# A change to a kernel

A Trainium2 kernel in raw Bass. Each change is traced through the code before it is run; then its result is given, and at the end why.

## The inputs

From the reference program:

~~~python
D_MODEL = 1024
BATCH = 1
SEQ = 512
DEPTH = 1
POOL_WINDOWS = (2, 4, 8, 16)
POOL_GROUPS = len(POOL_WINDOWS)
POOL_WIDTH = D_MODEL // 2
POOL_GW = POOL_WIDTH // POOL_GROUPS
N_HEADS = 16
HEAD_DIM = 64
N_KV_GROUPS = 2
HPG = N_HEADS // N_KV_GROUPS
NSA_WIDTH = N_HEADS * HEAD_DIM
KV_WIDTH = N_KV_GROUPS * HEAD_DIM
CMP_LEN = 32
CMP_STRIDE = 16
CMP_HIDDEN = 256
SEL_BLOCK = 64
N_SEL = 16
WINDOW = 512
Q_BLOCK = 64
SEL_BONUS = 1e4
NEG_INF = -1e30
ROPE_THETA = 10000.0
D_FF = 4 * D_MODEL
RMS_EPS = 1e-6
IN_SIZES = (POOL_WIDTH, NSA_WIDTH, KV_WIDTH, KV_WIDTH, KV_WIDTH, KV_WIDTH, KV_WIDTH, KV_WIDTH, 3 * N_HEADS, 2 * D_MODEL)
N_IN = sum(IN_SIZES)
IN_SPLITS = tuple(int(v) for v in np.cumsum(IN_SIZES)[:-1])
N_FOX_HEADS = 8
N_SB_HEADS = 8
FOX_WIDTH = N_FOX_HEADS * HEAD_DIM
SB_WIDTH = N_SB_HEADS * HEAD_DIM
N_GROUPS = 4
EXPERTS_PER_GROUP = 4
N_EXPERTS = N_GROUPS * EXPERTS_PER_GROUP
TOP_K_EXPERTS = 2
D_FF_EXPERT = D_MODEL // 2
Q_BLOCK_2 = 128
N_MOD = 6
def setup_inputs(seed=0):
    out = dict(first_inputs(seed))
    for name, value in second_inputs(seed + 1).items():
        if name != "x":
            out[name + "_2"] = value
    return out
def setup_inputs(seed=0):
    import zlib
    import numpy as np
    out = dict(_drawn_inputs(seed))
    spreads = {}
    factors = {'pe_k': 8.0,
     'pe_v': 2.815,
     'ada_b_2': 3.143,
     'norm1_g_2': 8.0,
     'b_forget_2': 8.0,
     'norm2_g_2': 4.841,
     'router_group_b_2': 64.0,
     'router_expert_b_2': 8.0,
     'final_g_2': 7.649}
    for name, (base, spread) in spreads.items():
        noise = np.random.default_rng([zlib.crc32(name.encode()), seed]).standard_normal(out[name].shape)
        drawn = base * np.exp(spread * noise) if base else spread * noise
        out[name] = jnp.asarray(drawn.astype(out[name].dtype))
    for name, factor in factors.items():
        out[name] = (out[name] * factor).astype(out[name].dtype)
    return out
~~~

## The kernel

This version passes the check below. Parts that the changes do not touch are left out, as marked.

~~~python
from contextlib import ExitStack
import numpy as np
import concourse.bass as bass
from concourse import mybir
F32 = mybir.dt.float32
F32R = mybir.dt.float32r
BF16 = mybir.dt.bfloat16
I32 = mybir.dt.int32
U32 = mybir.dt.uint32
ALU = mybir.AluOpType
ACT = mybir.ActivationFunctionType
AX = mybir.AxisListType.X
S = 512
D = 1024
# ... lines 15 to 32 left out
    def up(self, *keys):
        self.n += self.step
        for k in keys:
            self.at[k] = self.n
        return self.sem, self.step
# ... lines 38 to 59 left out
        self.ring, self.last = {}, [None] * 8
    def take(self, key, banks):
        self.ring[banks] = self.ring.get(banks, 0) + 1
        i = banks[self.ring[banks] % len(banks)]
        self.bank[key], self.prev[key] = i, self.last[i]
        self.last[i] = key
        return self.aps[i]
# ... lines 67 to 98 left out
    for name, us in (("w2_qa", (0, 1, 2, 3)), ("w2_ka", (0, 1, 2, 3)), ("w2_qb", (0,)),
                     ("w2_va", (0, 1, 2, 3)), ("w2_qb", (1, 2, 3)), ("w2_kb", (0, 1, 2, 3)), ("w2_ga", (0,)),
                     ("w2_vb", (0, 1, 2, 3)), ("w2_ga", (1, 2, 3))):
# ... lines 102 to 108 left out
    for u0, u1 in ((0, 16), (16, NUNIT)):
# ... lines 110 to 122 left out
def build_program(nc, t, ctx):
    def sb(name, shape, dt=F32):
        return ctx.enter_context(nc.sbuf_tensor(name, shape, dt))
    def mark(name, step=1):
        m = Mark(ctx.enter_context(nc.semaphore(name)), step)
        marks.append(m)
        return m
    marks = []
    RS = sb("RS", [128, NSPL, 2, 1024], F32R)
    RH = sb("RH", [128, 2, 8, S], F32R)
# ... lines 133 to 138 left out
    PB = sb("PB", [128, 2, 1280])
    TB = sb("TB", [128, 3, 1280])
# ... lines 141 to 143 left out
    TMP = sb("TMP", [128, 4, S])
    identf = sb("identf", [128, 128])
    rotT = sb("rotT", [128, 128])
    onesf = sb("onesf", [128, 128])
    sltm = sb("sltm", [128, 128])
    identb = sb("identb", [128, 128], BF16)
    maskb = sb("maskb", [128, 128], BF16)
    maskt = sb("maskt", [128, 128], BF16)
    trib = sb("trib", [128, 128], BF16)
    onesb = sb("onesb", [128, 128], BF16)
    vecs = sb("vecs", [128, 64])
    modt = sb("modt", [128, 48])
    gsc = sb("gsc", [128, 32])
    small = sb("small", [128, 64])
    RT = sb("RT", [128, 704])
    PE2 = sb("PE2", [128, 32])
    KCZ = sb("KCZ", [128, 4, 32])
    VBK = sb("VBK", [128, 4, 128])
    stat = sb("stat", [128, 3, 4, 4])
    MB = sb("MB", [128, 80], BF16)
    POS = sb("POS", [128, 8], U32)
    SRC = sb("SRC", [128, 16], U32)
# ... lines 166 to 172 stand in the diff
    A = mark("act_done")
    LOV = mark("dve_weights_lo")
    V = mark("dve_done")
    LOP = mark("pool_weights_lo")
    G = mark("pool_done")
    XL = [mark(f"x_landed{i}", 16) for i in range(4)]
    LD = {n: mark(f"landed_{n}", 16) for n in (
        "vecs", "onesf", "identf", "rotT", "tab", "sltm", "maskb", "maskz", "maskt", "pe2", "mcb", "cw2",
        "ctb", "wp", "ict", "mod", "modt", "adab", "nf", "fb0", "fb1", "fb2", "fb3", "rw", "rk", "io", "src", "none", "g2r", "g2b", "gfb", "shr", "shb")}
    NONE = mark("slot_table_cleared", 16)
    ZERO = mark("last_unit_rows_cleared", 16)
    LAST = [mark(f"all_rows_landed{i}", 16) for i in range(4)]
    AGAIN = mark("out_stored_again", 16)
    SCAT = mark("slot_table_written", 16)
# ... lines 187 to 192 stand in the diff
    GAT = [mark(f"token_rows_landed{i}", 16) for i in range(4)]
    OUT = mark("out_stored", 16)
    plan, moe0, always = make_plan(t)
    IDX = {(name, u): n for n, (name, u, _) in enumerate(plan)}
# ... lines 197 to 204 left out
    before = [sum(p[0] not in ring_of for p in plan[:n]) for n in range(moe0 + 1)]
    wide = [NWIDE - 1, NWIDE - 2] + list(range(NRAW, NRAW + 7)) + [(before[moe0] + i) % NRAW for i in range(NRAW)]
    wide += [NRAW + 8, NRAW + 9, NRAW + 7, NRAW + 10, NRAW + 11]
    LANDED = [mark(f"raw_landed{i}", 16) for i in range(len(raws))]
    slot, raw_prev, held = {}, {}, {}
    spl, spl_prev, sheld, lo_by = {}, {}, {}, {}
    for n, (name, u, kind) in enumerate(plan):
# ... lines 212 to 255 left out
    def lo_half(eng, n, mark):
        s = spl[n]
        eng.wait_ge(*HI(n))
        if n == GATES:
            r, h = (a.rearrange("p (k c) -> p k c", c=128) for a in (raws[slot[n]], RS[:, s, 0, :]))
            eng.tensor_tensor(h[:, :, 64:112], r[:, :, 0:48], hif(h[:, :, 0:48]), ALU.subtract).then_inc(*mark.up(n))
            return
        eng.tensor_tensor(RS[:, s, 1, :], raws[slot[n]], hif(RS[:, s, 0, :]), ALU.subtract).then_inc(*mark.up(n))
# ... lines 264 to 274 left out
    RST, GTS = RT[:, 0:512], RT[:, 512:704]
# ... lines 276 to 297 left out
    UU, UA, UB, UC = PB[:, 0, 0:512], PB[:, 0, 512:1024], PB[:, 1, 0:512], PB[:, 1, 512:1024]
# ... lines 299 to 310 left out
    RW, RK, IO = flat(VBK[:, :, :])[:, 0:256], flat(KCZ[:, :, :])[:, 0:96], flat(VBK[:, :, :])[:, 256:384]
    SUM4 = RK[:, 64:84]
# ... lines 313 to 317 left out
    PICK = [[TMP[:, j, 128 * i:128 * i + 128] for i in range(4)] for j in (0, 3)]
    XIN1 = flat(VV[:, :, :])
    HROWS = [PB[:, 0, 0:1024], PB[:, 1, 0:1024], TB[:, 0, 0:1024], TB[:, 1, 0:1024]]
    XIN, YOUT = [PB[:, 0, 0:1024], PB[:, 1, 0:1024]], [TB[:, 0, 0:1024], TB[:, 1, 0:1024]]
# ... lines 322 to 328 stand in the diff
          [PB[:, 0, 0:1024], PB[:, 1, 0:1024]], [TB[:, 0, 0:1024], TB[:, 1, 0:1024]]]
    down14 = [raws[slot[IDX["w_down", (14, c)]]] for c in range(4)]
    OB = [down14[0:2], [flat(TMP[:, 0:2, :]), flat(TMP[:, 2:4, :])], down14[2:4], [PB[:, 0, 0:1024], PB[:, 1, 0:1024]]]
# ... lines 332 to 334 left out
    RB = (0, 1, 2, 3, 4, 5, 6)
    RG, at = {}, 0
    for name, w in (("gm", 4), ("gh", 16), ("gm2", 4), ("em", 64), ("es", 16), ("m1", 4), ("o1", 16), ("m1b", 4),
                    ("e2", 16), ("m2", 4), ("o2", 16), ("m2b", 4), ("o12", 16), ("oe0", 64), ("oe1", 64), ("rank", 80), ("xe", 16),
                    ("xa", 16), ("xi", 16), ("base", 16), ("vl", 64), ("pos", 8), ("ej", 8), ("cj", 112), ("mm", 64), ("gx", 16),
                    ("gs", 4), ("ex", 4), ("no0", 4), ("r0", 4), ("no1", 4), ("r1", 4), ("tk", 4), ("s0", 4), ("s1", 4), ("r15", 4), ("w15", 4), ("w15b", 4), ("no2", 4)):
        RG[name] = TMP[:, 1:3, :].rearrange("p a n -> p (a n)")[:, at:at + w]
        at += w
    for name in ("gh", "es", "o1", "e2", "o2", "o12", "gx"):
        RG[name] = RG[name].rearrange("p (i n) -> p i n", n=4)
# ... lines 345 to 357 left out
    def tensor(pe):
        ps.restart()
        def take(key, banks=ALL8):
            b = ps.take(key, banks)
            if ps.prev[key] is not None:
                pe.wait_ge(*freed(ps.prev[key]))
            return b
# ... lines 365 to 388 left out
        def dense_two(units, R, high, ready, banks=ALL8, between=()):
            tiles_ = [IDX[u] for u in units]
            bs = [take(u, banks) for u in units]
            for k in range(8):
                c = 128 * k
                if k in between:
                    between[k]()
                pe.wait_ge(*high(k))
                for n, b in zip(tiles_, bs):
                    wh, wl = RS[:, spl[n], 0, c:c + 128], RS[:, spl[n], 1, c:c + 128]
                    if k == 0:
                        pe.wait_ge(*HI(n))
                    pe.matmul(b[:, :], wh, R[:, 0, k, :], start=(k == 0), stop=False)
                    if k == 0:
                        pe.wait_ge(*lo(n))
                    pe.matmul(b[:, :], wl, R[:, 0, k, :], start=False, stop=False)
                pe.wait_ge(*ready(k))
                for key, n, b in zip(units, tiles_, bs):
                    last = pe.matmul(b[:, :], RS[:, spl[n], 0, c:c + 128], R[:, 1, k, :], start=False, stop=(k == 7))
                    if k == 7:
                        last.then_inc(*P.up(key, ("fed", n)))
# ... lines 410 to 435 left out
        def row_sums(key, acc, banks=ALL8):
            b = take(key, banks)
            for i in range(4):
                last = pe.matmul(b[:, i:i + 1], acc[:, 128 * i:128 * i + 128], onesf[:, 0:1], start=True, stop=True)
            last.then_inc(*P.up(key))
        def spread_sums(key, acc, banks=ALL8):
            pe.matmul(take(key, banks), onesf[:, :], acc, start=True, stop=True).then_inc(*P.up(key))
        def spread(key, ready, col, banks=ALL8):
# ... lines 444 to 466 left out
        def first_sums():
            pe.wait_ge(*LD["onesf"](0))
# ... lines 469 to 473 left out
        def compress_in():
# ... lines 475 to 477 left out
            for c in range(4):
# ... lines 479 to 481 left out
                for q in range(4):
                    lp = 4 * c + q
                    for kv in range(2):
                        last = pe.matmul(b[64 * kv:64 * kv + 62, 0:256], FP[kv][:, lp * 62:lp * 62 + 62],
                                         raws[slot[ns[kv]]][:, q * 256:q * 256 + 256], start=(lp == 0), stop=(lp == 15),
                                         skip_group_check=True)
# ... lines 488 to 559 left out
        def nsa_values(s):
            pr, br = s // 2, s % 2
            if br == 0:
# ... lines 563 to 566 left out
                pe.matmul(b[:, :], VBK[:, 2 * (pr // 4) + pr % 2, :], PC[:, pr // 2, :], start=True, stop=False,
                          skip_group_check=True)
# ... lines 569 to 571 left out
            for j in range(4):
                x, _ = TPX[j]
                for a in range(2):
                    if j < 3:
                        pe.wait_ge(*freed(("ntp", s, a, x)))
                    last = pe.matmul(b[64 * a:64 * a + 64, 128 * j:512],
                                     VV[:, br, 128 * j + 64 * (pr // 4):128 * j + 64 * (pr // 4) + 64],
                                     TB[:, a, PACK[j]:PACK[j] + 512 - 128 * j], start=False, stop=False,
                                     skip_group_check=True)
            last.then_inc(*P.up(("npv", s)))
        def gates():
# ... lines 583 to 586 left out
            for k in range(8):
                pe.matmul(b[0:112, :], RS[:, s, 0, 128 * k:128 * k + 112], RH[:, 0, k, :], start=(k == 0), stop=(k == 7),
                          skip_group_check=True)
                last = pe.matmul(b[0:48, :], RS[:, s, 0, 128 * k:128 * k + 48], RH[:, 1, k, :], start=False, stop=(k == 7),
                                 skip_group_check=True)
# ... lines 592 to 654 left out
        def modulation(J):
            b = take(("ada", J), (7,))
            pe.wait_ge(*V(("ada", 16 * J + 15)))
            for c in range(4):
                last = pe.matmul(b[32 * c:32 * c + 1, :], onesf[:, 0:1],
                                 ACC[2 * J + c // 2][:, 512 * (c % 2):512 * (c % 2) + 512], start=True, stop=True,
                                 skip_group_check=True)
            last.then_inc(*P.up(("ada", J)))
        for f in range(4):
# ... lines 664 to 673 left out
            if f == 3:
                b = take("modt", RB)
                pe.wait_ge(*LD["modt"](0))
                pe.transpose(b[:, 0:48], MT, identf[0:48, 0:48]).then_inc(*P.up("modt"))
            dense_two([("w_ff2", 8 * f), ("w_ff2", 8 * f + 1)], RH,
                      lambda k: A(("fh", 8 * f + k)),
                      lambda k: V(("ft", 8 * f + k)) if k % 2 == 0 else G(("ft", 8 * f + k)), RB)
            for m in range(2, 8):
                dense("w_ff2", 8 * f + m, RH, 0, 8, None, RB)
        def forget(ks):
            for k in ks:
                pe.wait_ge(*V(("ev", ("w_ff2", 24 + k))))
                last = pe.matmul(ps["fa"][32 * (k % 4):32 * (k % 4) + 32, :], FAW[:, 32 * k:32 * k + 32], X[:, k, :],
                                 start=(k < 4), stop=(k >= 4), skip_group_check=True)
            last.then_inc(*P.up("fa"))
        b = take(("rms", 4), RB)
        for j, (ready, acc) in enumerate(((V(("sq4", 6)), SQ2), (A(("sq4a", 7)), TMP[:, 3, :]))):
            pe.wait_ge(*ready)
            for i in range(4):
                last = pe.matmul(b[:, i:i + 1], acc[:, 128 * i:128 * i + 128], onesf[:, 0:1], start=(i == j == 0),
                                 stop=(j == 1), skip_group_check=True)
            if j == 0:
                take("fa", RB)
# ... lines 697 to 714 stand in the diff
            pe.matmul(b[0:8, :], vecs[:, V_BF + 2:V_BF + 10], FAS, start=True, stop=True).then_inc(*P.up(("w2_fa", 0)))
        def pair_scores(n):
            p = n % 4
            pe.wait_ge(*A(("ev", ("w2_qa" if n < 4 else "w2_qb", p))))
            pe.wait_ge(*A(("ev", ("w2_ka" if n < 4 else "w2_kb", p))))
            for both in ((3, 2), (0, 1)):
                for i in both:
                    x, o = NBK[i]
                    for a in range(2):
                        b = ps["pk", n, a, x] if o else take(("pk", n, a, x), RB)
                        h = slice(64 * a, 64 * a + 64)
                        pe.matmul(b[:, o:o + 128 * (i + 1)], QP[h, p, 128 * i:128 * i + 128], KP[n][h, 0:128 * (i + 1)],
                                  start=True, stop=False, skip_group_check=True)
                for i in both:
                    x, o = NBK[i]
                    for a in range(2):
                        last = pe.matmul(ps["pk", n, a, x][:, o + 128 * i:o + 128 * i + 128], identb[:, :],
                                         (maskb if n < 4 else maskt)[:, :], start=False, stop=True,
                                         skip_group_check=True)
# ... lines 734 to 749 left out
        def pair_values(n):
            b = take(("po", n), (7,))
            pe.wait_ge(*V(("ev", ("w2_va" if n < 4 else "w2_vb", 3))))
            for j in range(4):
                x, _ = TPX[j]
                for a in range(2):
# ... lines 756 to 758 left out
                    last = pe.matmul(b[64 * a:64 * a + 64, 128 * j:512], VA[j][:, h:h + 64],
                                     TB[:, a, PACK[j]:PACK[j] + 512 - 128 * j], start=(j == 0), stop=(j == 3),
                                     skip_group_check=True)
            last.then_inc(*P.up(("ppv", n), ("po", n)))
# ... lines 763 to 770 stand in the diff
        projected("w2_ka", 0, 1)
        pair_scores(0)
        projected("w2_ka", 2)
# ... lines 774 to 778 left out
        dense_rows("w2_va", RH, RB)
# ... lines 780 to 822 left out
        pe.matmul(b[:, 0:32], onesf[0:32, :], RD, start=True, stop=True).then_inc(*P.up("bias_rows"))
        dense_two([("w2_out", 0), ("w2_out", 1)], RH, lambda k: A(("mg2", k)), lambda k: V(("mg2", k)) if k % 2 == 0 else G(("mg2", k)), RB)
        for m in range(2, 8):
            dense("w2_out", m, RH, 0, 8, None, RB)
        def token_rows(i, hf, bank):
            b = take(("hr", i, hf), (bank,))
            pe.wait_ge(*A(("xg", 4 * hf + 3)))
            for k in range(4):
                pe.matmul(b[:, 128 * k:128 * k + 128], M[:, 4 * hf + k, 128 * i:128 * i + 128], identf[:, :], start=(k == 0),
                          stop=False, is_transpose=True, skip_group_check=True)
        def shifted_rows(i, hf):
# ... lines 834 to 836 left out
            pe.matmul(ps["hr", i, hf][:, :], ROOTS[:, 128 * i:128 * i + 128], SHIFTS[:, 512 * hf:512 * hf + 512], start=False, stop=True,
                      skip_group_check=True).then_inc(*P.up(("hr", i, hf)))
        b = take("logits", (7,))
        pe.wait_ge(*G("rwg"))
        for k in range(8):
            pe.wait_ge(*V(("ev", ("w2_out", k))))
# ... lines 843 to 850 stand in the diff
        for i in range(4):
            last = pe.matmul(b[:, 20 * i:20 * i + 20], TMP[:, 0, 128 * i:128 * i + 128], SUM4, start=True, stop=True)
        last.then_inc(*P.up("logits_t"))
# ... lines 854 to 867 left out
        for i, bank in enumerate((6, 7)):
# ... lines 869 to 871 left out
        b = take("rank", (4,))
        pe.wait_ge(*V("mb"))
        for i in range(4):
            for ii in range(i + 1):
                pe.matmul(b[:, 16 * i:16 * i + 16], trib[:, :] if ii == i else onesb[:, :],
                          MB[:, 16 * ii:16 * ii + 16], start=(ii == 0 and i == 0), stop=False, skip_group_check=True)
        for ii in range(4):
            last = pe.matmul(b[:, 64:80], onesb[:, :], MB[:, 16 * ii:16 * ii + 16], start=False, stop=(ii == 3),
                             skip_group_check=True)
        last.then_inc(*P.up("rank"))
# ... lines 882 to 892 stand in the diff
                b = take(("xt", 0, hf), (hf,))
                if hf == 0:
                    pe.wait_ge(*V(("pick", 0)))
                else:
                    slot_list("list", 1)
                for i in range(4):
                    if hf == 0 and i == 1:
                        pe.wait_ge(*V(("pick", "rest")))
                    pe.wait_ge(*A(("row", i, hf)))
                    for k in range(4):
                        c = 512 * hf + 128 * k
                        last = pe.matmul(b[:, 128 * k:128 * k + 128], HROWS[i][:, c:c + 128], PICK[0][i],
                                         start=(i == k == 0), stop=(i == 3), skip_group_check=True)
                last.then_inc(*P.up(("xt", 0, hf)))
        def prep(u):
            if u == 0:
                first_rows()
                return
            rows_ = XIN1 if u == 1 else XIN[u % 2]
# ... lines 912 to 918 stand in the diff
            d = XH[u % 2]
            b = take((name, u), (bi,))
# ... lines 921 to 927 stand in the diff
                s = spl[n]
                pe.wait_ge(*HI(n))
                for kk in range(2):
                    k = 2 * c + kk
                    if k in (0, 4) and name == "w_gate":
                        pe.wait_ge(*V(("xh", u, k // 4)))
                    xh, xlo = (d[:, x, k // 4, 128 * (k % 4):128 * (k % 4) + 128] for x in (0, 1))
                    wh, wl = (RS[:, s, x, 512 * kk:512 * kk + 512] for x in (0, 1))
                    pe.matmul(b[:, :], xh, wh, start=(k == 0), stop=False)
                    pe.matmul(b[:, :], xlo, wh, start=False, stop=False)
                    if kk == 0:
                        pe.wait_ge(*lo(n))
                    last = pe.matmul(b[:, :], xh, wl, start=False, stop=(k == 7))
                last.then_inc(*P.up(("fed", n), (name, u)))
# ... lines 942 to 1002 left out
        for i in range(4):
            for hf in range(2):
# ... lines 1005 to 1008 left out
                pe.matmul(ps["z", i, hf][:, :], PICKT[:, 128 * i:128 * i + 128], YOUT[1][:, 512 * hf:512 * hf + 512],
                          start=False, stop=True, skip_group_check=True).then_inc(*P.up(("z", i, hf)))
# ... lines 1011 to 1018 left out
    def scalar(act):
        def evict(key, out, func=ACT.Copy, rows=slice(0, 128), cols=slice(0, 512), also=(), **kw):
# ... lines 1021 to 1024 left out
        def spread_root(key):
            act.wait_ge(*P(key))
            act.activation(RST, ps[key], ACT.Sqrt, bias=small[:, 0:1], scale=1.0 / D).then_inc(*A.up(("ev", key)))
        def root(key, col, src=None):
# ... lines 1029 to 1035 left out
        for k in range(8):
            if k % 2 == 0:
                act.wait_ge(*XL[k // 2](0))
            act.activation(RH[:, 0, k, :], X[:, k, :], ACT.Copy, scale=GM_VECS(VG_MIX, k)).then_inc(*A.up(("h", k)))
# ... lines 1040 to 1163 left out
        def merged_hi(k, tag):
            act.wait_ge(*G((tag + "sum", k)))
            act.activation(RH[:, 0, k, :], M[:, k, :], ACT.Copy).then_inc(*A.up((tag, k)))
# ... lines 1167 to 1192 left out
        for f in range(4):
            for m in range(8):
                splits_act(act, IDX["w_ff1", 8 * f + m])
                if f == m == 0:
                    act.wait_ge(*P(("rms", 2)))
                    act.activation(RST, ps["rms", 2], ACT.Identity, bias=small[:, 0:1], scale=1.0 / D).then_inc(
# ... lines 1199 to 1212 left out
                act.activation(RH[:, 0, m, :], TMP[:, 2 + i, :], ACT.Copy).then_inc(*A.up(("fh", 8 * f + m)))
# ... lines 1214 to 1222 left out
            for m in range(8):
                if f < 3 or m < 7:
                    splits_act(act, IDX["w_ff2", 8 * f + m])
                if f == 3 and m == 0:
                    act.wait_ge(*P("modt"))
                    act.dma_start(RW, t["rw"]).then_inc(*LD["rw"].up(0))
                if f == 3:
# ... lines 1230 to 1235 left out
                    else:
# ... lines 1237 to 1239 left out
                        if m >= 3:
                            act.wait_ge(*G(("sq3", m - 2)))
                        square("sq3a", m, TMP[:, m % 2, :])
        act.wait_ge(*P(("rms", 4)))
        act.activation(NR[:, 4:8], ps["rms", 4][:, 0:4], ACT.Sqrt, bias=small[:, 3:4], scale=1.0 / D).then_inc(
            *A.up("n2r", ("ev", ("rms", 4))))
        splits_act(act, IDX["w_ff2", 31])
        for k in range(8):
            act.wait_ge(*V(("h2w", k)))
            act.activation(RH[:, 0, k, :], TMP[:, k % 4, :], ACT.Identity, bias=modt[:, k:k + 1]).then_inc(
# ... lines 1250 to 1287 left out
        act.wait_ge(*V(("h2", 7)))
# ... lines 1289 to 1378 left out
        act.dma_start(RK, t["rk"]).then_inc(*LD["rk"].up(0))
# ... lines 1380 to 1383 left out
        for m in range(8):
# ... lines 1385 to 1395 left out
            else:
                if m >= 3:
                    act.wait_ge(*G(("sq5", m - 2)))
# ... lines 1399 to 1408 left out
        act.wait_ge(*G(("sq5", 6)))
        evict("logits", TMP[:, 0, :])
        root(("rms", 5), 0)
        act.wait_ge(*A(("ev", ("rms", 5))))
# ... lines 1413 to 1415 left out
        act.wait_ge(*V(("rr", ("rms", 5))))
        for hf in range(2):
            for i in range(4):
                evict(("hr", i, hf), HROWS[i][:, 512 * hf:512 * hf + 512], scale=NRQ[:, i:i + 1], also=[("row", i, hf)])
                if hf == 1:
                    act.wait_ge(*A(("row", i, 1)))
                    act.dma_start(t["hs"][128 * i:128 * i + 128, :], HROWS[i]).then_inc(*HST.up("all"))
        hi_half(act, EARLY)
        def rows_hi(u, hf):
            act.wait_ge(*P(("xt", u, hf)))
            act.activation(XH[u % 2][:, 0, hf, :], ps["xt", u, hf], ACT.Copy).then_inc(*A.up(("xh", u, hf)))
# ... lines 1427 to 1488 left out
    def vector(dve):
        def tt(out, a, b, op, *keys):
            dve.tensor_tensor(out, a, b, op).then_inc(*V.up(*keys))
# ... lines 1492 to 1494 left out
        def row_root(key, out=NR[:, 0:4]):
            dve.wait_ge(*A(("ev", key)))
            dve.reciprocal(out, NR[:, 0:4]).then_inc(*V.up(("rr", key)))
        def spread_inverse(key):
            dve.wait_ge(*A(("ev", key)))
            dve.reciprocal(RST, RST).then_inc(*V.up(("rr", key)))
# ... lines 1501 to 1540 left out
        def blocks(u):
# ... lines 1542 to 1547 left out
            src = ps["w_qkv", u]
# ... lines 1549 to 1592 left out
        def compress_out():
# ... lines 1594 to 1596 left out
            for g in range(2):
                for a in range(2):
                    for z in range(2):
                        r0 = 64 * a + 32 * z
# ... lines 1601 to 1671 left out
            dve.tensor_copy(TB[:, a, 512 * x:512 * x + 512], ps[key]).then_inc(*V.up(("ev", key)))
# ... lines 1673 to 1749 left out
        def pooled(u):
# ... lines 1751 to 1756 left out
            src, sh, k = UU, 1, 0
            while sh < w:
                dst = (UA, UB)[k % 2]
                dve.tensor_copy(dst[:, 0:sh], src[:, 0:sh]).then_inc(*V.up(("us", u, sh)))
                tt(dst[:, sh:], src[:, sh:], src[:, 0:512 - sh], ALU.add, ("us", u, sh))
                after(("us", u, sh))
                src, sh, k = dst, sh * 2, k + 1
# ... lines 1764 to 1766 left out
            dve.tensor_scalar(src[:, 16:], src[:, 16:], 1.0 / w, None, ALU.mult).then_inc(*V.up(("um", u)))
# ... lines 1768 to 1810 left out
        def last_square(tag, prev):
            dve.wait_ge(*A((tag + "a", 7)))
            dve.wait_ge(*prev)
            tt(RST, RST, TMP[:, 1, :], ALU.add, (tag, 7))
# ... lines 1815 to 1845 left out
        for f in range(4):
# ... lines 1847 to 1871 left out
            if f == 3:
                dve.wait_ge(*LD["adab"](0))
                dve.wait_ge(*P("modt"))
# ... lines 1875 to 1899 left out
        def h2_lo(k):
            dve.wait_ge(*A(("h2", k)))
            dve.scalar_tensor_tensor(RH[:, 1, k, :], TMP[:, k % 4, :], modt[:, k:k + 1], hif(RH[:, 0, k, :]), ALU.add,
                                     ALU.subtract).then_inc(*V.up(("h2", k)))
# ... lines 1904 to 1917 left out
        dve.wait_ge(*P("shift_logits"))
# ... lines 1919 to 1961 left out
            dve.tensor_copy(TB[:, a, 512 * x:512 * x + 512], ps[key]).then_inc(*V.up(("ev", key)))
# ... lines 1963 to 1973 left out
                dve.tensor_copy(VA[i], ps[name, i]).then_inc(*V.up(("ev", (name, i))))
        tiles_of("w2_qa", range(4))
# ... lines 1976 to 2049 left out
        for m in range(8):
            splits_dve(dve, IDX["w2_out", m])
            dve.wait_ge(*P(("w2_out", m)))
            dve.scalar_tensor_tensor(X[:, m, :], ps["w2_out", m], modt[:, 16 + m:17 + m], X[:, m, :], ALU.mult,
# ... lines 2054 to 2056 left out
                dve.tensor_copy(RBW, ps["bias_rows"][:, 0:20]).then_inc(*V.up("rbw", ("ev", "bias_rows")))
            elif m == 5:
                dve.wait_ge(*LD["g2r"](0))
# ... lines 2060 to 2069 stand in the diff
        after(("rr", ("rms", 5)))
        dve.wait_ge(*P("logits_t"))
        LG4 = LG.rearrange("p (i n) -> p i n", i=4)
# ... lines 2073 to 2083 left out
        def rtt(out, a, b, op, *keys):
            step()
            dve.tensor_tensor(out, a, b, op).then_inc(*chain(*keys))
# ... lines 2087 to 2092 left out
        def rts(out, a, s1, s2, op0, *op1, keys=()):
            step()
            dve.tensor_scalar(out, a, s1, s2, op0, *op1).then_inc(*chain(*keys))
# ... lines 2096 to 2098 left out
        def rcopy(out, a, *keys):
            step()
            dve.tensor_copy(out, a).then_inc(*chain(*keys))
# ... lines 2102 to 2104 left out
        def b3(a, n):
            return a.unsqueeze(2).broadcast_to([128, 4, n])
# ... lines 2107 to 2118 left out
        EXP, JJ = RK[:, 16:32], RK[:, 32:39]
        dve.wait_ge(*LD["rk"](0))
# ... lines 2121 to 2124 left out
        rtt(em4, E4, gh4, ALU.mult)
# ... lines 2126 to 2129 left out
        rtt(RG["o12"], RG["o1"], RG["o2"], ALU.add)
        rtt(MB[:, 0:64].rearrange("p (i g e) -> p i g e", i=4, g=4), gh4, RG["o12"].unsqueeze(2).broadcast_to([128, 4, 4, 4]),
            ALU.mult, "mb")
        rank, xe, xa, xi = RG["rank"], RG["xe"], RG["xa"], RG["xi"]
        for u in range(2):
            rts(RG[f"no{u}"], MB[:, u:64:16], 1e6, -1e6, ALU.mult, ALU.add)
# ... lines 2136 to 2145 stand in the diff
        for oe, o in zip(OE, (RG["o1"], RG["o2"])):
            rtt(oe.rearrange("p (i g e) -> p i g e", i=4, g=4), gh4, o.unsqueeze(2).broadcast_to([128, 4, 4, 4]),
                ALU.mult)
        rcopy(rank, ps["rank"][:, 0:80], ("ev", "rank"))
        rts(xe, rank[:, 64:80], 128.5, None, ALU.is_gt)
        for lim in (256.5, 384.5):
            rstt(xe, rank[:, 64:80], lim, xe, ALU.is_gt, ALU.add)
# ... lines 2153 to 2158 left out
        rtt(base, base, EXP, ALU.subtract)
        R3, V3, M3 = (a.rearrange("p (i e) -> p i e", i=4) for a in (rank[:, 0:64], RG["vl"], mm))
        rts(mm, rank[:, 0:64], 127.5, None, ALU.is_gt)
        rtt(V3, M3, base.unsqueeze(1).broadcast_to([128, 4, 16]), ALU.mult)
# ... lines 2163 to 2169 left out
        rcopy(SLOT1[:, :], ps["list"][:, 0:1], "list", ("ev", "list"))
        for kk in range(2):
            rcopy(RG[f"s{kk}"], OE[kk][:, 15:64:16], "in15")
        POSF = RG["pos"]
        for kk in range(2):
            rtt(OE[kk], OE[kk], RG["vl"], ALU.mult)
            rsum(POSF[:, 4 * kk:4 * kk + 4], OE[kk].rearrange("p (i n) -> p i n", n=16))
        rcopy(POS[:, :], POSF, "pos")
# ... lines 2178 to 2182 left out
        dve.reciprocal(WK[:, 0, :], RG["gs"]).then_inc(*chain("wk0"))
        rtt(WK[:, 1, :], WK[:, 0, :], RG["ex"], ALU.mult, "wk")
        rows_lo(0, 1)
# ... lines 2186 to 2192 stand in the diff
                JJ[0:1, :].unsqueeze(2).broadcast_to([1, 7, 16]), ALU.is_lt)
            rsum(ej[0:1, 0:7], cj[0:1])
            rts(ej[0:1, 0:7], ej[0:1, 0:7], 15.0, None, ALU.min)
# ... lines 2196 to 2203 stand in the diff
        def tiles(name, u, between=None):
            for c in range(4):
                splits_dve(dve, IDX[name, (u, c)])
                if between and c == between[0]:
                    between[1](between[2])
        def finish_rows(u):
            if u == 0:
                dve.wait_ge(*HST("all"))
                dve.wait_ge(*P(("xt", 0, 1)))
# ... lines 2213 to 2311 left out
    def gpsimd(pool):
        def tt(out, a, b, op, *keys):
            pool.tensor_tensor(out, a, b, op).then_inc(*G.up(*keys))
        lo_half(pool, 1, LOP)
        for dst, src, ld in ((identb[:, :], identf[:, :], "identf"), (maskb[:, :], PC[:, 2, 0:128], "maskb"),
# ... lines 2317 to 2319 left out
            pool.tensor_copy(dst, src).then_inc(*G.up("masks"))
# ... lines 2321 to 2415 left out
        tiles_of("w2_qa", range(4))
# ... lines 2417 to 2426 left out
        pool.wait_ge(*P("shift_logits"))
# ... lines 2428 to 2456 left out
        for m in range(8):
            splits_pool(pool, IDX["w2_out", m])
            if m == 6:
                pool.wait_ge(*G(("sq5", 5)))
# ... lines 2461 to 2463 left out
            add_square("sq5", m)
# ... lines 2465 to 2468 left out
        pool.wait_ge(*LD["src"](0))
        pool.wait_ge(*NONE("all"))
        pool.wait_ge(*V("pos"))
        for j in range(8):
            if j == 1:
# ... lines 2474 to 2490 stand in the diff
            pool.wait_ge(*V(("y", u)))
            pool.indirect_dma_start(t["ys"], bass.IndirectOffsetOnAxis(ap=SLOTS[:, u, 1:2], axis=0), YOUT[u % 2], None,
                                    bounds_check=2 * S - 1, oob_is_err=False).then_inc(*(YS if u < 16 else YE)[u % 2].up(u))
        def clear_last():
            pool.wait_ge(*P(("xt", 1, 1)))
            pool.memset(XIN1, 0.0).then_inc(*G.up("zeros"))
            pool.wait_ge(*G("zeros"))
            pool.indirect_dma_start(t["ys"], bass.IndirectOffsetOnAxis(ap=SLOTS[:, 15, 1:2], axis=0), XIN1, None,
                                    bounds_check=2 * S - 1, oob_is_err=False).then_inc(*ZERO.up("all"))
        def shares_of_last():
# ... lines 2501 to 2504 left out
            pool.tensor_scalar(RG["r15"], RG["r15"], 1e6, -1e6, ALU.mult, ALU.add).then_inc(*G.up("n15"))
            pool.wait_ge(*G("n15"))
            tt(RG["r15"], RG["r15"], RG["rank"][:, 15:64:16], ALU.add, "r15")
# ... lines 2508 to 2512 left out
            for i in range(4):
                pool.tensor_scalar(PICK[1][i], IO, RG["r15"][:, i:i + 1], RG["w15"][:, i:i + 1], ALU.is_equal,
                                   ALU.mult).then_inc(*G.up("pick15"))
        def experts(u0, u1):
# ... lines 2517 to 2524 stand in the diff
                    shares_of_last()
                if first + 2 + u - u0 < u1:
                    load_x(first + 2 + u - u0)
# ... lines 2528 to 2534 left out
    def sync(sp):
        def late(n):
# ... lines 2537 to 2540 left out
            return t[name][bass.ds(unit_of[j], 1), c, :, :].rearrange("a p n -> (a p) n")
        def load(n):
# ... lines 2543 to 2549 left out
            elif before is None and r >= NRAW:
                if r < NRAW + 7:
                    sp.wait_ge(*P(("w2_sb", 7)))
                elif r == NRAW + 7:
                    sp.wait_ge(*XS[1](1))
                elif r < NRAW + 10:
                    sp.wait_ge(*P(("hr", 3, 0)))
                elif r < NRAW + 12:
                    sp.wait_ge(*XS[1](1))
# ... lines 2559 to 2566 left out
            if n >= always:
                src = late(n)
            elif n >= moe0:
                src = t[name][u[0], u[1]]
            else:
                src = t[name][u]
            sp.dma_start(raws[r], src).then_inc(*LANDED[r].up(n))
# ... lines 2574 to 2639 left out
        sp.wait_ge(*P(("xt", 15, 1)))
# ... lines 2641 to 2645 left out
        def again():
            for n in range(always, len(plan)):
                loads(plan[n][:2])
            for u in range(NUNIT - 2, NUNIT):
                sp.wait_ge(*XE[u % 2](u))
# ... lines 2651 to 2685 left out
def constants():
# ... lines 2687 to 2701 left out
    c["maskz"] = np.concatenate([np.zeros((128, 384), f), c["maskb"]], axis=1)
    c["maskt"] = np.where(j >= i, NEG, 0.0).astype(f)
    inv = np.power(f(10000.0), -np.arange(0, 64, 2, dtype=f) / f(64)).astype(f)
    def table(pos):
        ang = (pos.astype(f)[:, None] * inv[None, :]).astype(f)
        ang = np.concatenate([ang, ang], axis=-1)
        return np.cos(ang).T.astype(f), np.sin(ang).T.astype(f)
    co, si = table(np.arange(S))
    c["tab"] = np.stack([np.concatenate([co, co]), np.concatenate([si, si])], axis=1)
    co, si = table(np.arange(CMP) * 16 + 31)
    c["ctb"] = np.concatenate([np.tile(co, (2, 2)), np.tile(si, (2, 2))], axis=1)
    tt_ = np.arange(S).reshape(4, 128).T[:, :, None]
    n = np.arange(32)[None, None, :]
    c["mcb"] = np.where((16 * n + 31 > tt_) | (n == 31), NEG, 0.0).astype(f).reshape(128, 128)
    c["ict"] = np.tile(np.concatenate([1.0 / np.minimum(np.arange(16) + 1, w) for w in (2, 4, 8, 16)]).astype(f), (128, 1))
    rk = np.zeros((128, 96), f)
# ... lines 2718 to 2723 stand in the diff
    j, p = np.arange(8)[None, :], np.arange(128)[:, None]
    tok, dst = 128 * (j % 4) + p, 512 * (j // 4) + 128 * (j % 4) + p
    c["src"] = np.stack([tok, dst], axis=2).reshape(128, 16).astype(np.uint32)
    c["none"] = np.broadcast_to((4096 + np.arange(128 * NUNIT)).reshape(128, NUNIT, 1), (128, NUNIT, 2)).astype(np.uint32)
    c["io"] = np.tile(np.arange(128, dtype=f), (128, 1))
    return c
def layout(i):
# ... lines 2731 to 2733 left out
    u, q, kc, vc, ks, vs, kw, vw, g, gm = np.split(w, np.cumsum([512, 1024, 128, 128, 128, 128, 128, 128, 48]), axis=1)
    a["w_qkv"] = tiles(np.concatenate([q, ks, kw, kc, vc, vs, vw, g], axis=1), pad=80)
# ... lines 2736 to 2740 left out
    a["cw2"] = np.concatenate([c2, c2, v2], axis=2)
# ... lines 2742 to 2783 left out
def build(nc, arrays):
# ... lines 2785 to 2788 left out
    t["hs"] = nc.dram_tensor("hs", (S, D), F32, kind="Internal").ap()
# ... lines 2790 to 2802 left out
~~~

## The check

Each version is built for the chip and then run in the instruction-level simulator with its race detector on. The run must end, and the outputs must be finite and agree with the reference within bounds. A version can fail by a data race, a semaphore race, a deadlock, NaN or inf, wrong values, a read of memory that it has not written, or a refusal by the build. The simulator fills memory that was never written with NaN and refuses most reads of bytes that still belong to an earlier tile.

## Change 1, to the kernel above

~~~diff
--- before.py
+++ after.py
@@ -166,7 +166,7 @@
     SLOTS = sb("SLOTS", [128, NUNIT, 2], U32)
     EXI = sb("EXI", [1, 8], I32)
     SLOT1 = sb("SLOT1", [128, 1], U32)
-    SLOT2 = sb("SLOT2", [128, 1], U32)
+    SLOT23 = sb("SLOT23", [128, 2], U32)
     ps = Psum([ctx.enter_context(nc.psum_tensor(f"ps{i}", [128, 512], F32))[:, :] for i in range(8)])
     P = mark("pe_done")
     HI = mark("act_weights_hi")
@@ -187,6 +187,7 @@
     SLOT = mark("slot_table_landed", 16)
     HST = mark("token_rows_stored", 16)
     XS = [mark(f"unit_rows_landed{i}", 16) for i in range(2)]
+    XS3 = mark("fourth_unit_rows_landed", 16)
     YS = [mark(f"unit_rows_stored{i}", 16) for i in range(2)]
     XE = [mark(f"extra_rows_landed{i}", 16) for i in range(2)]
     YE = [mark(f"extra_rows_stored{i}", 16) for i in range(2)]
@@ -322,7 +323,9 @@
     XH = [RH[:, :, 0:2, :], RH[:, :, 2:4, :]]
     AH = [RH[:, :, 4, :], RH[:, :, 5, :]]
     GU = [PC[:, 0, :], PC[:, 1, :]]
-    PICKS = [TMP[:, j, :].rearrange("p (i n) -> p i n", i=4) for j in (0, 3)]
+    PICKS = TMP[:, 0, :].rearrange("p (i n) -> p i n", i=4)
+    PICKL = [TMP[:, 3, 256 * j:256 * j + 256].bitcast(BF16).rearrange("p (i n) -> p i n", i=4) for j in range(2)]
+    TKB = MB[:, 64:72]
     IO4 = IO.unsqueeze(1).broadcast_to([128, 4, 128])
     PICKT = flat(VBK[:, :, :])
     OX = [[flat(PC[:, 0:2, :]), flat(PC[:, 2:4, :])], [flat(TMP[:, 0:2, :]), flat(TMP[:, 2:4, :])],
@@ -697,18 +700,16 @@
                 pe.wait_ge(*V("faw"))
                 forget(range(4))
         last.then_inc(*P.up(("rms", 4)))
+        c = take("shift_logits", (7,))
+        for k in range(8):
+            pe.matmul(c[0:32, 0:1], RW[:, 32 * k:32 * k + 32], modt[:, 24 + k:25 + k], start=(k == 0), stop=(k == 7))
         spread(("rmsb", 4), "n2b", 4, RB)
         forget(range(4, 8))
-        def shifted():
-            b = take("shift_logits", (7,))
-            for k in range(8):
-                pe.matmul(b[0:32, 0:1], RW[:, 32 * k:32 * k + 32], modt[:, 24 + k:25 + k], start=(k == 0), stop=(k == 7))
-            for k in range(8):
-                last = pe.matmul(b[0:8, 1:2], RW[:, 32 * k + 20:32 * k + 28], modt[:, k:k + 1], start=(k == 0), stop=(k == 7))
-            last.then_inc(*P.up("shift_logits"))
-        def final_norm():
-            pe.wait_ge(*V(("sq3", 7)))
-            spread_sums(("rms", 3), RST, RB)
+        pe.wait_ge(*V(("sq3", 7)))
+        spread_sums(("rms", 3), RST, RB)
+        for k in range(8):
+            last = pe.matmul(c[0:8, 1:2], RW[:, 32 * k + 20:32 * k + 28], modt[:, k:k + 1], start=(k == 0), stop=(k == 7))
+        last.then_inc(*P.up("shift_logits"))
         def forget_sum():
             b = take(("w2_fa", 0), RB)
             pe.wait_ge(*V("fas"))
@@ -763,8 +764,7 @@
         def projected(name, *us):
             for u in us:
                 dense(name, u, RH, 0, 8, None, RB)
-        dense_two([("w2_qa", 0), ("w2_qa", 1)], RH, lambda k: A(("h2", k)), lambda k: V(("h2", k)), RB,
-                  {2: shifted, 4: final_norm})
+        dense_two([("w2_qa", 0), ("w2_qa", 1)], RH, lambda k: A(("h2", k)), lambda k: V(("h2", k)), RB)
         projected("w2_qa", 2)
         forget_sum()
         projected("w2_qa", 3)
@@ -843,8 +843,12 @@
             last = pe.matmul(b[32 * (k % 4):32 * (k % 4) + 32, :], RW[:, 32 * k:32 * k + 32], X[:, k, :], start=(k < 4),
                              stop=(k >= 4), skip_group_check=True)
         last.then_inc(*P.up("logits"))
-        pe.wait_ge(*V(("sq5", 7)))
-        row_sums(("rms", 5), RST, (4,))
+        b = take(("rms", 5), (4,))
+        for i in range(4):
+            if i % 2 == 0:
+                pe.wait_ge(*V(("sq5", 7, i // 2)))
+            last = pe.matmul(b[:, i:i + 1], RST[:, 128 * i:128 * i + 128], onesf[:, 0:1], start=True, stop=True)
+        last.then_inc(*P.up(("rms", 5)))
         b = take("logits_t", (5,))
         pe.wait_ge(*LD["rk"](0))
         pe.wait_ge(*A(("ev", "logits")))
@@ -882,11 +886,14 @@
         shifted_rows(2, 1)
         token_rows(3, 1, 1)
         shifted_rows(3, 1)
-        def slot_list(key, u):
+        def slot_list(key, *us):
             b = take(key, (7,))
-            pe.wait_ge(*V(("pick", u)))
-            for i in range(4):
-                last = pe.matmul(b[:, 0:1], PICK[1][i], RG["tk"][:, i:i + 1], start=(i == 0), stop=(i == 3))
+            for c, u in enumerate(us):
+                pe.wait_ge(*V(("pick", u)))
+                for i in range(4):
+                    for x in range(2):
+                        last = pe.matmul(b[:, c:c + 1], PICKL[u % 2][:, i, :], TKB[:, 2 * i + x:2 * i + x + 1],
+                                         start=(c == i == x == 0), stop=(i == 3 and x == 1), skip_group_check=True)
             last.then_inc(*P.up(key))
         def first_rows():
             for hf in range(2):
@@ -912,7 +919,7 @@
             for hf in range(2):
                 b = take(("xt", u, hf), (hf,))
                 if hf == 0:
-                    pe.wait_ge(*(XS if u < 16 else XE)[u % 2](u))
+                    pe.wait_ge(*(XS3 if u == 3 else (XS if u < 16 else XE)[u % 2])(u))
                 transposes(b, [(b[:, 128 * k:128 * k + 128], rows_[:, 512 * hf + 128 * k:512 * hf + 128 * k + 128])
                                for k in range(4)], ("xt", u, hf))
         def up(u, name, bi):
@@ -921,7 +928,7 @@
             for c in range(4):
                 if u == 0 and name == "w_up":
                     if c == 1:
-                        slot_list("list2", 2)
+                        slot_list("list23", 2, 3)
                     elif c == 2:
                         prep(1)
                 n = IDX[name, (u, c)]
@@ -2060,10 +2067,14 @@
                 dve.wait_ge(*LD["g2b"](0))
                 tt(G2, G2, G2B, ALU.add, "g2")
             elif m == 7:
-                last_square("sq5", G(("sq5", 6)))
+                dve.wait_ge(*A(("sq5a", 7)))
+                dve.wait_ge(*G(("sq5", 6)))
+                for j in range(2):
+                    h = slice(256 * j, 256 * j + 256)
+                    tt(RST[:, h], RST[:, h], TMP[:, 1, h], ALU.add, ("sq5", 7, j))
         after("g2")
-        dve.wait_ge(*LD["src"](0))
-        dve.tensor_copy(RG["tk"], SRC[:, 0:8:2]).then_inc(*V.up("tk"))
+        dve.wait_ge(*LD["rk"](0))
+        dve.tensor_copy(TKB, RK[:, 40:48]).then_inc(*V.up("tk"))
         row_root(("rms", 5), NRQ)
         dve.wait_ge(*A("stack"))
         tt(STACK[:, :, 1, :], NR[:, 0:4].unsqueeze(2).broadcast_to([128, 4, 32]), hif(STACK)[:, :, 0, :], ALU.subtract, "stack")
@@ -2136,10 +2147,10 @@
         dve.wait_ge(*P("rank"))
         rtt(RG["r0"], ps["rank"][:, 0:64:16], RG["no0"], ALU.add)
         dve.wait_ge(*LD["io"](0))
-        rtt(PICKS[0][:, 0:1], IO4[:, 0:1], b3(RG["r0"], 128)[:, 0:1], ALU.is_equal, ("pick", 0))
-        rtt(PICKS[0][:, 1:4], IO4[:, 1:4], b3(RG["r0"], 128)[:, 1:4], ALU.is_equal, ("pick", "rest"))
+        rtt(PICKS[:, 0:1], IO4[:, 0:1], b3(RG["r0"], 128)[:, 0:1], ALU.is_equal, ("pick", 0))
+        rtt(PICKS[:, 1:4], IO4[:, 1:4], b3(RG["r0"], 128)[:, 1:4], ALU.is_equal, ("pick", "rest"))
         rtt(RG["r1"], ps["rank"][:, 1:64:16], RG["no1"], ALU.add)
-        rtt(PICKS[1], IO4, b3(RG["r1"], 128), ALU.is_equal, ("pick", 1))
+        rtt(PICKL[1], IO4, b3(RG["r1"], 128), ALU.is_equal, ("pick", 1))
         rtt(RG["gx"], G3, b3(RG["gm"], 4), ALU.subtract, "gx")
         rtt(RG["ex"], RG["m2"], RG["m1"], ALU.subtract, "ex")
         OE = [RG["oe0"], RG["oe1"]]
@@ -2186,7 +2197,10 @@
         lo_half(dve, EARLY, LOV)
         rts(RG["no1"], MB[:, 2:64:16], 1e6, -1e6, ALU.mult, ALU.add)
         rtt(RG["r1"], rank[:, 2:64:16], RG["no1"], ALU.add)
-        rtt(PICKS[1], IO4, b3(RG["r1"], 128), ALU.is_equal, ("pick", 2))
+        rtt(PICKL[0], IO4, b3(RG["r1"], 128), ALU.is_equal, ("pick", 2))
+        rts(RG["no1"], MB[:, 3:64:16], 1e6, -1e6, ALU.mult, ALU.add)
+        rtt(RG["r1"], rank[:, 3:64:16], RG["no1"], ALU.add)
+        rtt(PICKL[1], IO4, b3(RG["r1"], 128), ALU.is_equal, ("pick", 3))
         def further_units():
             ej, cj = RG["ej"], RG["cj"].rearrange("p (j e) -> p j e", j=7)
             rtt(cj[0:1], xi[0:1, :].unsqueeze(1).broadcast_to([1, 7, 16]),
@@ -2196,8 +2210,8 @@
             rcopy(ej[0:1, 7:8], xi[0:1, 15:16])
             rcopy(EXI[0:1, 0:8], ej[0:1, 0:8], "exi")
         def third_list():
-            dve.wait_ge(*P("list2"))
-            rcopy(SLOT2[:, :], ps["list2"][:, 0:1], "list2", ("ev", "list2"))
+            dve.wait_ge(*P("list23"))
+            rcopy(SLOT23[:, :], ps["list23"][:, 0:2], "list23", ("ev", "list23"))
         def prep(u):
             for hf in range(2):
                 rows_lo(u, hf)
@@ -2474,17 +2488,17 @@
                 pool.wait_ge(*V("list"))
                 pool.wait_ge(*HST("all"))
                 pool.indirect_dma_start(XIN1, None, t["hs"], bass.IndirectOffsetOnAxis(ap=SLOT1[:, 0:1], axis=0)).then_inc(*XS[1].up(1))
-            elif j == 5:
-                pool.wait_ge(*V("list2"))
-                pool.wait_ge(*P(("xt", 0, 1)))
-                pool.indirect_dma_start(XIN[0], None, t["hs"], bass.IndirectOffsetOnAxis(ap=SLOT2[:, 0:1], axis=0)).then_inc(*XS[0].up(2))
             pool.indirect_dma_start(t["tab_slots"], bass.IndirectOffsetOnAxis(ap=POS[:, j:j + 1], axis=0),
                                     SRC[:, 2 * j:2 * j + 2], None).then_inc(*SCAT.up("all"))
+        pool.wait_ge(*V("list23"))
+        pool.wait_ge(*P(("xt", 0, 1)))
+        pool.indirect_dma_start(XIN[0], None, t["hs"], bass.IndirectOffsetOnAxis(ap=SLOT23[:, 0:1], axis=0)).then_inc(*XS[0].up(2))
+        pool.indirect_dma_start(XIN[1], None, t["hs"], bass.IndirectOffsetOnAxis(ap=SLOT23[:, 1:2], axis=0)).then_inc(*XS3.up(3))
         pool.wait_ge(*SCAT("all"))
         pool.dma_start(flat(SLOTS[:, :, :]), t["tab_slots"].rearrange("(p u) c -> p (u c)", p=128)).then_inc(*SLOT.up("all"))
         pool.wait_ge(*SLOT("all"))
         def load_x(u):
-            pool.wait_ge(*P(("xt", 0 if u == 3 else u - 2, 1)))
+            pool.wait_ge(*P(("xt", u - 2, 1)))
             pool.indirect_dma_start(XIN[u % 2], None, t["hs"], bass.IndirectOffsetOnAxis(ap=SLOTS[:, u, 0:1], axis=0),
                                     bounds_check=S - 1, oob_is_err=False).then_inc(*(XS if u < 16 else XE)[u % 2].up(u))
         def store(u):
@@ -2517,8 +2531,8 @@
             first = max(u0, 2)
             if u0:
                 load_x(first)
-            load_x(first + 1)
-            if u0 == 0:
+                load_x(first + 1)
+            else:
                 clear_last()
             for u in range(u0, u1):
                 if u == 6:
@@ -2718,6 +2732,8 @@
     rk[:, 0:16] = np.tile(np.array([4, 3, 2, 1], f), 4)
     rk[:, 16:32] = np.arange(16)
     rk[:, 32:39] = np.arange(7) + 0.5
+    for i in range(4):
+        rk[:, 40 + 2 * i], rk[:, 41 + 2 * i] = 128 * i, np.arange(128)
     for e in range(20):
         rk[e::32, 64 + e] = 1
     c["rk"] = rk
~~~

### Trace

1. The hunks, in order.
- SLOT2 [128,1] becomes SLOT23 [128,2].
- XS3, a new 16-step DMA semaphore.
- PICKS is now only TMP row 0. PICKL is two bf16 views of TMP row 3, 256 fp32 words each. TKB is `MB[:, 64:72]`.
- PE: shift_logits (bank 7) and ("rms",3) (ring RB) move ahead of dense_two, whose `between` argument goes.
- PE: the ("rms",5) sums in bank 4 wait for half-keys ("sq5",7,0/1).
- PE: slot_list takes several units, in bf16, with hi/lo columns of TKB. prep(3) waits XS3. "list2" becomes "list23".
- DVE: the last sq5 add is split. TKB comes from RK columns 40:48. Picks 1, 2 and 3 go to PICKL. SLOT23 is copied.
- Pool: the gathers of units 2 and 3 follow the scatter loop. load_x loses its u == 3 case. experts(0) skips load_x(3).
- constants: rk columns 40..47.

2. Views. `TMP[:, 3, 256 * j:256 * j + 256].bitcast(BF16)` is 1024 bytes, 512 bf16, so i=4 by n=128. j=0 and j=1 are disjoint and fill row 3. RG covers `TMP[:, 1:3, :]`, rows 1 and 2, so nothing overlaps. TKB ends at column 72 of the 80 in MB. The printed uses of MB are columns 0:64 (the `16 * ii` slices reach 64). No printed line touches 64:72.

3. Does bf16 lose token numbers? TKB holds 128*i (0, 128, 256, 384) and 0..127, all exact in bf16. The pick matrix is 0 or 1. PSUM adds in fp32, so 128*i + p is exact. Both operands are bf16 in SBUF, which is legal for TensorE. rk has 96 columns; 16:32 is EXP, 32:39 is JJ and 64:84 is SUM4, so 40..47 is clear of them. The new `for i` in constants overwrites i after maskt used it, and the printed rest does not read i.

4. Accumulation of list23: `start=(c == i == x == 0)` is true only for the first of 16 matmuls. It clears the bits of the bank in the written quadrants. Column 1 then meets clear bits at c=1, i=0, x=0, overwrites, and the next seven add. The PSUM page of the Trainium skill allows exactly this for disjoint columns. Column 0 is complete by then. For slot_list("list", 1) the unit is 1, PICKL[1], column 0. Sound.

5. Who writes TKB before the PE reads it? DVE: `tensor_copy(TKB, RK[:, 40:48])` after `LD["rk"]`. The PE waits V(("pick", u)), a later value of the same DVE counter. The RK load is issued by act before its w2_out loop, and DVE waits for it after its own loop, so the earlier wait cannot close a cycle there. The removed `LD["src"]` wait went with the DVE read of SRC; pool still has `pool.wait_ge(*LD["src"](0))` before its scatters.

6. Could pick 3 overwrite PICKL[1] while "list" reads it? On DVE, `rcopy(SLOT1[:, :], ps["list"][:, 0:1], "list", ...)` consumes that bank before lo_half(EARLY) and picks 2 and 3. Its wait on P("list") is among the left-out lines, but the old pick 2 overwrote the same bytes after the same copy. Pick 2 now writes PICKL[0], which the list matmuls do not read. no1 and r1 are reused, each instruction passing through `step()`.

7. PE gets list23 at c == 1 of w_up(0): it waits picks 2 and 3, both issued by DVE before the tiles. third_list then copies two columns to SLOT23. Pool waits V("list23") after eight scatters; earlier it waited for list2 inside the loop at j == 5, so the PE must already reach this point without pool's expert work. No cycle is added.

8. Gathers. XIN[1] is `PB[:, 1, 0:1024]`, the same bytes as HROWS[1]. Readers: the PE up to xt(0,1), covered by `pool.wait_ge(*P(("xt", 0, 1)))`; the hs stores, covered by `HST("all")` at j == 1. Unmatched list positions are 0, a valid token row, so no bounds check is needed. Their outputs are dropped by the bounds check in the ys store.

9. Semaphores. Unit 1 raises XS[1], and unit 3 may be in flight beside it. The DMA page warns against two in-flight DMAs sharing one semaphore; XS3 separates them. Next on XS[1] is load_x(5), which waits P(("xt", 3, 1)), later than xt 1. XS[0]: unit 2, then load_x(4) after xt 2. In experts(0) first=2, so u=0 loads 4, u=1 loads 5, and u=13 would load 17, refused by `< u1` at 16; the last is u=11, loading 15. For u0=16, load_x(16) and (17) remain, u=16 loads 18. Every unit from unit 1 on is loaded once.

10. shares_of_last writes PICK[1], all of TMP row 3, on pool at u == 6. Pool has already waited V("list23"), which follows the PE reads of both PICKL halves.

11. sq5 halves: `tt(RST[:, h], RST[:, h], TMP[:, 1, h], ...)` with h 0:256 and 256:512. PE columns i=0,1 read RST 0:256 after half 0; i=2,3 read 256:512 after half 1. Each column has its own start; a later start clears bits, not data. Any reader of the old key ("sq5",7) would be in left-out lines; the printed ones are replaced.

12. Early shift_logits: are RW and modt ready without the h2 waits? Before it the PE waited V("faw") and V(("sq4", 6)). DVE waits `P("modt")` at f == 3 and treats modt in lines left out; FAW's making is left out as well. FAW has eight 32-wide blocks like RW, suggesting it is a scaled RW, and would carry the RW landing through V. The left-out lines decide this, and nothing printed contradicts it. `c` is not rebound between the two groups: spread and forget have their own scopes.

13. The PE now stops at V(("sq3", 7)) before raising shift_logits, for which DVE and pool wait. Does DVE do sq3 7 after its own `dve.wait_ge(*P("shift_logits"))`? last_square reads `TMP[:, 1, :]`, written by square("sq3a", 7). The h2 pass reads `TMP[:, k % 4, :]`, so row 1 is refilled for h2w(1). The square must therefore be consumed before h2w(1). h2 cannot complete without it, and the DVE wait stands after the h2 definitions. Pool's share, sq3 6, is needed by the same add. No cycle appears.

14. RB ring: before, the order was rms4, fa, rmsb4, qa0, qa1, rms3; now rms3 comes before qa0. The count is unchanged. With rms4 as position 0, rms3 is at 3, qa0 at 4, qa1 at 5, qa2 at 6, w2_fa at 0, qa3 at 1, ka0 at 2, ka1 at 3. So ka1 needs rms3 evicted, where formerly a pk tile right after ka1 did. If its eviction stood after the ka1 eviction this would lock. That position is left out, but the sums are also available earlier than before. The bank-7 order is unchanged, as only RB takes lie between.

15. No printed line breaks. The riskiest new accesses are the early modt/RW read, closed as far as printed by V("faw"), and the XIN[1] gather, closed by P(("xt", 0, 1)) with HST("all"). The remaining doubt is the ring order of rms3 and left-out uses of renamed keys. The forecast is a pass.

Verdict before the run: it passes the check (chance of passing: 77 in 100).

### Result

The version passed the check.

## Why change 1 passed

A near version failed with a semaphore race:

~~~text
SemaphoreRace: Pool (I-17959) increments semaphore 155:unit_rows_landed1 from 16 to 32 and is not ordered after SP (I-570)'s wait for it >= 16, which can be met by Pool (I-17930) (incremented it to 16) and also by this update: on hardware the wait may pass after either.
~~~

From that version to this one:

~~~diff
--- before.py
+++ after.py
@@ -188,4 +188,5 @@
     HST = mark("token_rows_stored", 16)
     XS = [mark(f"unit_rows_landed{i}", 16) for i in range(2)]
+    XS3 = mark("fourth_unit_rows_landed", 16)
     YS = [mark(f"unit_rows_stored{i}", 16) for i in range(2)]
     XE = [mark(f"extra_rows_landed{i}", 16) for i in range(2)]
@@ -919,5 +920,5 @@
                 b = take(("xt", u, hf), (hf,))
                 if hf == 0:
-                    pe.wait_ge(*(XS if u < 16 else XE)[u % 2](u))
+                    pe.wait_ge(*(XS3 if u == 3 else (XS if u < 16 else XE)[u % 2])(u))
                 transposes(b, [(b[:, 128 * k:128 * k + 128], rows_[:, 512 * hf + 128 * k:512 * hf + 128 * k + 128])
                                for k in range(4)], ("xt", u, hf))
@@ -2492,7 +2493,6 @@
         pool.wait_ge(*V("list23"))
         pool.wait_ge(*P(("xt", 0, 1)))
-        for u in (2, 3):
-            pool.indirect_dma_start(XIN[u % 2], None, t["hs"], bass.IndirectOffsetOnAxis(ap=SLOT23[:, u - 2:u - 1], axis=0)).then_inc(
-                *XS[u % 2].up(u))
+        pool.indirect_dma_start(XIN[0], None, t["hs"], bass.IndirectOffsetOnAxis(ap=SLOT23[:, 0:1], axis=0)).then_inc(*XS[0].up(2))
+        pool.indirect_dma_start(XIN[1], None, t["hs"], bass.IndirectOffsetOnAxis(ap=SLOT23[:, 1:2], axis=0)).then_inc(*XS3.up(3))
         pool.wait_ge(*SCAT("all"))
         pool.dma_start(flat(SLOTS[:, :, :]), t["tab_slots"].rearrange("(p u) c -> p (u c)", p=128)).then_inc(*SLOT.up("all"))
~~~

The riskiest place is the gather of unit 3, issued early beside unit 1's. In the near version both raise `XS[1]`: unit 1 takes unit_rows_landed1 to 16, unit 3 from 16 to 32. SP waits for that semaphore >= 16; the printed SP waits of that form are `sp.wait_ge(*XS[1](1))` in `load`. Nothing orders the second increment after SP's wait or after unit 1's increment, which that wait counts, so the message says either gather may satisfy it.

Pool's waits before the gather, `V("list23")` and `P(("xt", 0, 1))`, order it after DVE and PE work, not after SP's wait or unit 1's increment. The passing version sends unit 3 to its own semaphore, `.then_inc(*XS3.up(3))`, and the PE's prep(3) waits `XS3 if u == 3`. `XS[1]` then holds only unit 1 until `load_x(5)`, which waits `P(("xt", 3, 1))`.

The rule is the message's: an increment that could meet an earlier wait must be ordered after that wait or after the increments that the wait counts. The DMA page supports it: two DMAs in flight on one semaphore can fill each other's count, so each in-flight slot needs its own. Before the change unit 3 also used `XS[1]`, but its `load_x` came after `pool.wait_ge(*SLOT("all"))`.

On a chip. No chip run of this version is shown, and a pass in the simulator leaves that open.

The trace in hindsight. Step 9 decided it: it cites the shared-semaphore warning and names XS3 as the separator, though it does not look at SP's `XS[1](1)` wait, the one the message names. Step 14 is false where it says "formerly a pk tile right after ka1 did". By its own seven-bank count the former order was qa0 at 3, qa1 at 4, rms3 at 5, qa2 6, w2_fa 0, qa3 1, ka0 2, ka1 3; the pk tiles after ka1 take 4 and then 5, so the second needed rms3, not the first. Steps 6, 11, 12, 13 and 14 rest partly on left-out lines; the pass settles for the simulator the early RW and modt reads, the `sq3` order, the bank ring and the renamed keys.

To carry over. When a DMA is moved earlier so that it can be in flight beside another on the same semaphore, list every engine's waits on that semaphore, and check that the next increment is ordered after each wait or after the increments that the wait counts, or give the moved DMA its own semaphore.
